# A change to a kernel

A Trainium2 kernel in raw Bass. Each change is traced through the code before it is run; then its result is given, and at the end why.

## The inputs

From the reference program:

~~~python
D_MODEL = 1024
BATCH = 1
SEQ = 128
DEPTH = 1
DEC_BATCH = 1
DEC_SEQ = 256
PAST_LEN = 128
GRID_W = 64
POOL_WIDTH = 512
POOL_GROUPS = 4
POOL_GROUP_DIM = POOL_WIDTH // POOL_GROUPS
POOL_WINDOWS = (2, 4, 8, 16)
MLSTM_HEADS = 4
MLSTM_HEAD_DIM = 128
MLSTM_WIDTH = MLSTM_HEADS * MLSTM_HEAD_DIM
MIX_WIDTH = POOL_WIDTH + MLSTM_WIDTH
N_DIR = 2
GATE_COLS = N_DIR * 2 * MLSTM_HEADS
IN_COLS = POOL_WIDTH + 4 * MLSTM_WIDTH + GATE_COLS
CHUNK = 64
N_EXPERTS = 64
TOP_K = 6
N_EXPERT_GROUPS = 8
TOPK_GROUPS = 4
EXPERT_DIM = 256
SHARED_DIM = 256
ROUTED_SCALE = 2.5
N_MOD = 6
EPS = 1e-6
kernel_name = "hybrid_pool_mlstm_moe_flow_step"
_drawn_inputs = setup_inputs
def setup_inputs(seed: int = 0) -> dict:
    key = jax.random.key(seed)
    ks = jax.random.split(key, 26)
    D = D_MODEL
    H, Dh = MLSTM_HEADS, MLSTM_HEAD_DIM
    def nrm(k, shape, s):
        return jax.random.normal(k, shape, jnp.float32) * s
    def gain(k):
        return 1.0 + nrm(k, (DEPTH, D), 0.05)
    b_i = nrm(ks[0], (DEPTH, N_DIR, 1, H), 0.1)
    b_f = 3.0 + 3.0 * jax.random.uniform(ks[1], (DEPTH, N_DIR, 1, H), jnp.float32)
    return {
        "x_prompt": nrm(ks[2], (BATCH, SEQ, D), 1.0),
        "x_sample": nrm(ks[3], (DEC_BATCH, DEC_SEQ, D), 1.0),
        "state_C": nrm(ks[4], (DEC_BATCH, DEPTH, N_DIR, H, Dh, Dh), 0.3),
        "state_n": nrm(ks[5], (DEC_BATCH, DEPTH, N_DIR, H, Dh), 0.3),
        "state_m": nrm(ks[6], (DEC_BATCH, DEPTH, N_DIR, H), 1.0),
        "c": nrm(ks[7], (DEC_BATCH, D), 1.0),
        "c_ctx": nrm(ks[8], (D,), 1.0),
        "w_ada": nrm(ks[9], (DEPTH, D, N_MOD * D), 0.5 * D ** -0.5),
        "b_ada": nrm(ks[10], (DEPTH, N_MOD * D), 0.1),
        "g_pre_mix": gain(ks[11]),
        "w_in": nrm(ks[12], (DEPTH, D, IN_COLS), D ** -0.5),
        "b_gate": jnp.concatenate([b_i, b_f], axis=2),
        "w_pool": nrm(ks[13], (DEPTH, POOL_GROUPS, POOL_GROUP_DIM, POOL_GROUP_DIM), POOL_GROUP_DIM ** -0.5),
        "pool_scale": 1.0 + nrm(ks[14], (DEPTH, POOL_WIDTH), 0.1),
        "w_out": nrm(ks[15], (DEPTH, MIX_WIDTH, D), MIX_WIDTH ** -0.5),
        "g_post_mix": gain(ks[16]),
        "g_pre_ffn": gain(ks[17]),
        "w_router": nrm(ks[18], (DEPTH, D, N_EXPERTS), D ** -0.5),
        "b_router": nrm(ks[19], (DEPTH, N_EXPERTS), 0.01),
        "w_expert_gu": nrm(ks[20], (DEPTH, N_EXPERTS, D, 2 * EXPERT_DIM), D ** -0.5),
        "w_expert_down": nrm(ks[21], (DEPTH, N_EXPERTS, EXPERT_DIM, D), EXPERT_DIM ** -0.5),
        "w_shared_gu": nrm(ks[22], (DEPTH, D, 2 * SHARED_DIM), D ** -0.5),
        "w_shared_down": nrm(ks[23], (DEPTH, SHARED_DIM, D), SHARED_DIM ** -0.5),
        "g_post_ffn": gain(ks[24]),
    }
def setup_inputs(seed=0):
    import zlib
    import numpy as np
    out = dict(_drawn_inputs(seed))
    spreads = {}
    factors = {'g_post_ffn': 4.048}
    for name, (base, spread) in spreads.items():
        noise = np.random.default_rng([zlib.crc32(name.encode()), seed]).standard_normal(out[name].shape)
        drawn = base * np.exp(spread * noise) if base else spread * noise
        out[name] = __import__('jax').numpy.asarray(drawn.astype(out[name].dtype))
    for name, factor in factors.items():
        out[name] = (out[name] * factor).astype(out[name].dtype)
    return out
~~~

## The kernel

This version passes the check below. Parts that the changes do not touch are left out, as marked.

~~~python
from contextlib import ExitStack
import numpy as np
import concourse.bass as bass
from concourse import mybir
P = 128
D = 1024
NC = D // P
T_CTX, T_LAT = 128, 256
T = T_CTX + T_LAT
NT = T // P
GRID_W = 64
WINDOWS = (2, 4, 8, 16)
H = 4
DH = 128
DV = DH + 1
MW = H * DH
NE = 64
NG = 8
TOPK = 6
TOPG = 4
F = 256
CAP = 64
EPS = 1e-6
ROUTED_SCALE = 2.5
# ... lines 25 to 37 stand in the diff
ALU = mybir.AluOpType
ACT = mybir.ActivationFunctionType
AX = mybir.AxisListType
C_IDENT = 0
C_TRI = C_IDENT + P
# ... lines 43 to 51 stand in the diff
    c[:, C_IDENT:C_IDENT + P] = np.eye(P)
    c[:, C_TRI:C_TRI + P] = i[:, None] < i[None, :]
# ... lines 54 to 62 stand in the diff
    for t in range(n):
        lo, hi = max(t - w // 2, 0), min(t + w - w // 2, n)
# ... lines 65 to 73 left out
class Chain:
    def __init__(self, engine, semaphore, count=0):
        self.engine, self.semaphore, self.count = engine, semaphore, count
    def add(self, instruction):
        instruction.then_inc(self.semaphore, 1)
        self.count = self.count + 1
    def wait(self):
        self.engine.wait_ge(self.semaphore, self.count)
    def link(self, instruction):
        self.add(instruction)
        self.wait()
def build_layer(nc, t_in, t_out):
    with ExitStack() as ctx:
        cursor = [(nc.sbuf_base + 31) // 32 * 32]
        def at(name, shape, offset, dt=F32):
            return nc.alloc_sbuf_tensor_at(name, shape, dt, offset=offset)
        def place(name, shape, dt=F32):
            n = int(np.prod(shape[1:])) * 4
            n = (n + 31) // 32 * 32
            o = cursor[0]
            cursor[0] += n
            return nc.alloc_sbuf_tensor_at(name, shape, dt, offset=o)
# ... lines 96 to 99 left out
        def sem(name):
            return ctx.enter_context(nc.semaphore(name))
        w_gu, w_dn, w_lo, tail = [], [], [], []
# ... lines 103 to 108 left out
        tT_lo = at("tT_lo", [P, NC, T], cursor[0], F32R)
        hT_at = cursor[0]
        hT = place("hT", [P, NC, T])
        w_hi = [at(f"w_hi{k}", [P, NC // 2, MW], tail[k], F32R) for k in range(2)]
# ... lines 113 to 132 stand in the diff
        g_in = at("g_in", [36, T], BC)
        g_lf = at("g_lf", [36, T], BC + 1536)
        g_t = at("g_t", [36, T], BC + 3072)
# ... lines 136 to 155 left out
        onehot = [at("onehot0", [P, NT, P], BC + 15360, F32R), at("onehot1", [P, NT, P], BC + 16896, F32R)]
        onehotT = [at("onehotT0", [P, NT, P], BC + 18432, F32R), at("onehotT1", [P, NT, P], Z + 24576, F32R)]
        posm = at("posm", [P, NT, NE], BC + 19968)
# ... lines 159 to 165 stand in the diff
        qT = at("qT", [P, H, T], Z + 12288)
        kT = at("kT", [P, H, T], Z + 18432)
        v1 = at("v1", [P, NT, H, DV], Z + 24576)
# ... lines 169 to 187 left out
        emask = at("emask", [P, NT, NE], R + 3136)
        top2 = at("top2", [P, NT * NG, 8], Z + 24576)
# ... lines 190 to 202 stand in the diff
        rden = small[:, 9:12]
        wsum = small[:, 12:15]
# ... lines 205 to 212 left out
        def bank(b, a=0, z=512):
            return psum[:, 512 * b + a:512 * b + z]
        x_in, ct_in, const_in = sem("x_in"), sem("ct_in"), sem("const_in")
        rows_in, gate_in, pool_in = sem("rows_in"), sem("gate_in"), sem("pool_in")
        state_in, router_in, grow2_in = sem("state_in"), sem("router_in"), sem("grow2_in")
        gu_in = [sem(f"gu_in{s}") for s in range(SLOTS)]
        dn_in = [sem(f"dn_in{s}") for s in range(SLOTS)]
        gu_used = [sem(f"gu_used{s}") for s in range(SLOTS)]
        dn_used = [sem(f"dn_used{s}") for s in range(SLOTS)]
# ... lines 222 to 228 left out
        abs_ready, soft_ready, scans_ready, w_ready, nat_ready = (
            sem("abs_ready"), sem("soft_ready"), sem("scans_ready"), sem("w_ready"), sem("nat_ready"))
        gT_done, gT_ready, em_ready, ktok_done, ktok_ready = (
            sem("gT_done"), sem("gT_ready"), sem("em_ready"), sem("ktok_done"), sem("ktok_ready"))
        w_hi_ready, w_lo_ready, half_used = sem("w_hi_ready"), sem("w_lo_ready"), sem("half_used")
        th_ready, tl_ready, mhi_ready = sem("th_ready"), sem("tl_ready"), sem("mhi_ready")
        dT_done, dT_ready, yp_done, yp_ready = sem("dT_done"), sem("dT_ready"), sem("yp_done"), sem("yp_ready")
        st_done, nm_done, masked, e_ready, p_ready = (
            sem("st_done"), sem("nm_done"), sem("masked"), sem("e_ready"), sem("p_ready"))
        pv_read, state_done = sem("pv_read"), sem("state_done")
        pv_done, nd_ready, unit_ready, kw_ready, c_ready = (
            sem("pv_done"), sem("nd_ready"), sem("unit_ready"), sem("kw_ready"), sem("c_ready"))
        yml_ready, mT_done, mT_ready, mods_out, mods_final = (
            sem("yml_ready"), sem("mT_done"), sem("mT_ready"), sem("mods_out"), sem("mods_final"))
        bc_in = [sem("bc_ctx_in"), sem("bc_lat_in")]
        wo_done, msq, tn_ready, x1_ready, xsq, hp_ready, hi_ready, lo_ready = (
            sem("wo_done"), sem("msq"), sem("tn_ready"), sem("x1_ready"), sem("xsq"), sem("hp_ready"),
            sem("hi_ready"), sem("lo_ready"))
        h2T_done, h2T_ready = sem("h2T_done"), sem("h2T_ready")
# ... lines 248 to 253 stand in the diff
        f_done, f_added = sem("f_done"), sem("f_added")
        oh_ready, gathered, hg_ready, wsl_ready = sem("oh_ready"), sem("gathered"), sem("hg_ready"), sem("wsl_ready")
        hgT_done, hgT_ready, ident_ready = sem("hgT_done"), sem("hgT_ready"), sem("ident_ready")
        ohT_done, ohT_ready, yhi_ready, y_ready = sem("ohT_done"), sem("ohT_ready"), sem("yhi_ready"), sem("y_ready")
        grow2_ready, gate_out, gate_rows_in, total_done, fsq, y_out = (
            sem("grow2_ready"), sem("gate_out"), sem("gate_rows_in"), sem("total_done"),
            sem("fsq"), sem("y_out"))
        mod_dram = nc.dram_tensor("mod_rows", [2, 12, 512], F32).ap()
        def rows_to_dram(engine, m, first, end, semaphore):
            engine.dma_start(mod_dram[m, first:end, :].rearrange("i (j x) -> j i x", j=4), modrow[m:m + 97:32, first:end, :])\
                .then_inc(semaphore, 16)
        def row_from_dram(engine, dst, m, first, semaphore):
# ... lines 266 to 272 left out
        w_egu = t_in["w_expert_gu"][0].rearrange("e (p c) n -> e p c n", c=NC)
        w_edn = t_in["w_expert_down"][0].rearrange("e (p j) n -> e p j n", j=2)
# ... lines 275 to 278 left out
        PRE = len(order) // SLOTS
# ... lines 280 to 290 left out
        def dn_base(s):
            return 1 if s == SLOTS - 1 else 0
# ... lines 293 to 324 left out
        def three(t, out, lhs, rhs, start, stop):
            t.matmul(out, lhs[0], rhs[0], start=start, stop=False)
# ... lines 327 to 333 stand in the diff
            first = T_CTX - 1 if tile == 0 else T - 1 - P * (tile - 1)
            last = first - P
            return slice(first, last if last >= 0 else None, -1)
        def blocks(d):
            return [(0, 0), (1, 1), (1, 2) if d == 0 else (2, 1), (2, 2)]
        def products(t, n):
# ... lines 340 to 353 left out
            for qs in range(NT):
                mine = [b for b in range(4) if bl[b][1] == qs]
                for b in mine:
# ... lines 357 to 362 stand in the diff
            for i in range(NT):
                src = t_in["x_prompt"][0] if i == 0 else t_in["x_sample"][0, P * (i - 1):P * i, :]
                sp.dma_start(x[:, i, :], src).then_inc(x_in, 16)
            for i, name in enumerate(order):
                s = i % SLOTS
                if i >= SLOTS:
                    sp.wait_ge(gu_used[s], i // SLOTS)
                sp.dma_start(w_gu[s][:, :, :], chunk_source(name)).then_inc(gu_in[s], 16)
                if name == "s":
                    wait_chunk(sp, "w1")
                    sp.dma_start(w_dn[s][:, :, :], w_sdn).then_inc(dn_in[s], 16)
            for e in range(SLOTS):
                sp.wait_ge(gu_used[e], PRE)
                sp.dma_start(w_gu[e][:, :, :], w_egu[e]).then_inc(gu_in[e], 16)
# ... lines 377 to 390 stand in the diff
                for half in range(2):
                    s = 2 * q + half
                    e = sp.value_load(table_e[0:1, bass.ds(jj * 4 + (NE + s), 1)], min_val=0, max_val=NE - 1)
                    sp.wait_ge(gu_used[s], jj + (PRE + NE // SLOTS))
                    sp.dma_start(w_gu[s][:, :, :], w_egu[bass.ds(e, 1)].rearrange("e p c n -> p (e c) n"))\
                        .then_inc(gu_in[s], 16)
                    sp.wait_ge(dn_used[s], jj + (NE // SLOTS + dn_base(s)))
                    sp.dma_start(w_dn[s][:, :, :], w_edn[bass.ds(e, 1)].rearrange("e p j n -> p (e j) n"))\
                        .then_inc(dn_in[s], 16)
# ... lines 400 to 413 left out
            for i in range(NT):
                sp.wait_ge(y_out, i + 1)
                dst = t_out[0][0] if i == 0 else t_out[1][0, P * (i - 1):P * i, :]
# ... lines 417 to 420 left out
        def _(a):
# ... lines 422 to 614 left out
            def actT_evac(count):
                a.wait_ge(aT_done, count)
# ... lines 617 to 626 left out
            def hgT_evac(p):
                for n in range(2):
# ... lines 629 to 662 stand in the diff
                a.nop()
# ... lines 664 to 671 left out
        def _(v):
# ... lines 673 to 675 left out
            own.wait()
# ... lines 677 to 765 left out
            def outputs(n):
# ... lines 767 to 779 left out
                for i in range(NT):
                    dst = hsum[:, i, DH * h:DH * (h + 1)]
# ... lines 782 to 798 left out
            def probabilities(n):
# ... lines 800 to 804 left out
                sa, sb = 2 * (h % 2), 2 * (h % 2) + 1
# ... lines 806 to 870 left out
            def sh_a(i):
                v.wait_ge(silu_ready, i + 1)
                if i:
                    v.wait_ge(aT_done, i)
                v.tensor_tensor(act[:, :, :].rearrange("s j q -> s q j"), sil[:, :].rearrange("s (q j) -> s q j", j=2),
                                bank(SH_BANK[i], F, 2 * F).rearrange("s (q j) -> s q j", j=2), ALU.mult)\
                    .then_inc(a_ready, 1)
# ... lines 878 to 919 left out
            def f_first(i):
                if i == 0:
                    v.wait_ge(out_sem, 32)
                for n in range(2):
                    if (i, n) != (NT - 1, 1):
                        v.wait_ge(f_done, 2 * i + n + 1)
                    else:
                        v.wait_ge(dn_used[SLOTS - 1], 1)
                    v.tensor_copy(f_acc[:, i, 512 * n:512 * (n + 1)], bank(5 + n)).then_inc(f_added, 1)
            sh_a(1)
            v.wait_ge(grow2_in, 32)
            v.tensor_tensor(modrow[:, 10:12, :], modrow[:, 10:12, :], grow[:, 0, :, :], ALU.mult).then_inc(grow2_ready, 1)
# ... lines 932 to 936 left out
            own.wait()
            own.link(v.tensor_copy(comb2[:, :, :, 0], comb[:, :, :]))
            own.link(v.tensor_tensor(comb2[:, :, :, 1], comb[:, :, :], comb2[:, :, :, 0].bitcast(F32), ALU.subtract))
            v.wait_ge(pos_done, 1)
# ... lines 941 to 1020 stand in the diff
            def f_add(p):
                for c in range(6):
                    i, n = divmod(c, 2)
                    v.wait_ge(f_done, p * 6 + (5 + c + 1))
# ... lines 1025 to 1049 stand in the diff
                own.link(v.tensor_tensor(hg[:, :, :].rearrange("p n x -> p (n x)"), bank(2 * i, 0, 1024),
                                         gate_rows[:, min(i, 1), :], ALU.mult))
# ... lines 1052 to 1061 left out
        def _(g):
# ... lines 1063 to 1101 left out
        def _(t):
# ... lines 1103 to 1167 left out
            for w in "qkvou":
# ... lines 1169 to 1175 left out
                if w == "v":
                    t.wait_ge(w_ready, 2)
                    t.wait_ge(nat_ready, 9)
                    for a_ in range(3):
                        for tile in range(NT):
                            col = T + 24 * a_ + 8 * tile
# ... lines 1182 to 1217 left out
            def scores(h):
                if h >= 2:
                    t.wait_ge(p_ready, 2 * (h - 1))
                sa, sb = 2 * (h % 2), 2 * (h % 2) + 1
# ... lines 1222 to 1334 left out
            for k in range(NT):
                ins = t.matmul(bank(3, NT * NE, NT * NE + NE), ones, emask[:, k, :], start=(k == 0), stop=(k == 2))
            ins.then_inc(pos_done, 1)
# ... lines 1338 to 1349 stand in the diff
                every = [(i, part) for i in range(NT) for part in (h_hi, h_lo)]
                for k in parts:
                    i, part = every[k]
# ... lines 1353 to 1361 left out
            def combine(p, c, par):
                i, n = divmod(c, 2)
                t.wait_ge(f_added, p * 6 + (c + 5))
                for part in (y_hi, y_lo):
# ... lines 1366 to 1387 stand in the diff
                gather(nxt, 0, (3, 4, 5))
                combine(p, 1, nxt)
                gather(nxt, 1, (0, 1, 2))
                combine(p, 2, nxt)
                gather(nxt, 1, (3, 4, 5))
                combine(p, 3, nxt)
                transposes(p + (NT + 1))
                combine(p, 4, nxt)
# ... lines 1396 to 1442 stand in the diff
                t.nop()
            def total_so_far(c):
# ... lines 1445 to 1452 left out
            def all_outputs(par):
                last_outputs(par, 0)
                total_so_far(3)
                last_outputs(par, 1)
# ... lines 1457 to 1470 stand in the diff
                all_outputs(1)
_INS = ["x_prompt", "x_sample", "state_C", "state_n", "state_m", "c", "c_ctx", "w_ada", "b_ada", "g_pre_mix", "w_in",
# ... lines 1473 to 1475 left out
def kernel(**inputs):
# ... lines 1477 to 1484 left out
    for key, a in arrays.items():
        t_in[key[3:]] = nc.dram_tensor(key, a.shape, mybir.dt.from_np(a.dtype), kind="ExternalInput").ap()
    t_out = [nc.dram_tensor(f"out_{i}", shape, F32, kind="ExternalOutput").ap() for i, shape in enumerate(_OUTS)]
# ... lines 1488 to 1490 left out
~~~

## The check

Each version is built for the chip and then run in the instruction-level simulator with its race detector on. The run must end, and the outputs must be finite and agree with the reference within bounds. A version can fail by a data race, a semaphore race, a deadlock, NaN or inf, wrong values, a read of memory that it has not written, or a refusal by the build. The simulator fills memory that was never written with NaN and refuses most reads of bytes that still belong to an earlier tile.

## Change 1, to the kernel above

~~~diff
--- before.py
+++ after.py
@@ -25,13 +25,53 @@
 NEG = -1e30
 BIG = 1e30
 FAR = 4096.0
-ROUNDS = T // CAP - 1
-N_OVER = (T * TOPK) // (CAP + 1) + 1
-N_OVER += N_OVER % 2
+BLOCK = 32
+SLOTS = 4
+FIXED = 4
+TRIPLES = 6
+SINGLES = 22
+FIRST_SINGLE = NE - SINGLES
+ROUNDS = -(-(T - BLOCK) // CAP)
+N_OVER = (T * TOPK) // (BLOCK + 1) + 1
+N_OVER += -N_OVER % 4
 N_TAB = NE + N_OVER + 2
-MAIN_PAIRS = NE // 2
 OVER_PAIRS = N_OVER // 2
-SLOTS = 4
+LIFT = float(1 << 20)
+def blocks_of(rank):
+    if rank < FIXED:
+        return 2
+    return 3 if rank < FIXED + TRIPLES else 1 if rank >= FIRST_SINGLE else 2
+def plan():
+    three = list(range(FIXED, FIXED + TRIPLES))
+    two = list(range(FIXED + TRIPLES, FIRST_SINGLE))
+    one = list(range(FIRST_SINGLE, NE))
+    wide = (SINGLES - TRIPLES) // 2
+    kinds = [("3+1", TRIPLES), ("2+1+1", wide), ("2+2", (len(two) - wide) // 2)]
+    total = sum(n for _, n in kinds)
+    where = sorted(((k + 0.5) / n, name) for name, n in kinds for k in range(n))
+    groups = [[(r, 2) for r in range(f, f + 2)] for f in range(0, FIXED, 2)]
+    for _, name in where:
+        if name == "3+1":
+            groups.append([(three.pop(0), 3), (one.pop(0), 1)])
+        elif name == "2+2":
+            groups.append([(two.pop(0), 2), (two.pop(0), 2)])
+        else:
+            groups.append([(two.pop(0), 2), (one.pop(0), 1), (one.pop(0), 1)])
+    assert not three and not two and not one and len(groups) == FIXED // 2 + total
+    out = []
+    for g in groups:
+        first, made = 0, []
+        for r, n in g:
+            assert n == blocks_of(r)
+            made.append((r, first, n))
+            first += n
+        assert first == 4
+        out.append(made)
+    return out
+PLAN = plan()
+GROUPS = len(PLAN)
+LOADS = [r for g in PLAN for r, _, _ in g]
+assert GROUPS % 2 == 0 and sorted(LOADS) == list(range(NE)) and LOADS[:FIXED] == list(range(FIXED))
 F32 = mybir.dt.float32
 F32R = mybir.dt.float32r
 I32 = mybir.dt.int32
@@ -43,9 +83,11 @@
 C_ONES = C_TRI + P
 C_MASK = C_ONES + P
 C_IOTA = C_MASK + 2 * P
-C_RANK = C_IOTA + NE
-C_ROUND = C_RANK + 1
-C_END = C_ROUND + ROUNDS
+C_RANK = C_IOTA + P
+C_INDEX = C_RANK + 1
+C_ROUND = C_INDEX + 1
+C_KEY = C_ROUND + ROUNDS
+C_END = C_KEY + NE
 def shape_constants():
     c = np.zeros((P, C_END), np.float32)
     i = np.arange(P)
@@ -54,9 +96,11 @@
     c[:, C_ONES:C_ONES + P] = 1.0
     c[:, C_MASK:C_MASK + P] = np.where(i[:, None] > i[None, :], NEG, 0.0)
     c[:, C_MASK + P:C_MASK + 2 * P] = np.where(i[:, None] < i[None, :], NEG, 0.0)
-    c[:, C_IOTA:C_IOTA + NE] = np.arange(NE)
+    c[:, C_IOTA:C_IOTA + P] = np.arange(P)
     c[:, C_RANK] = i + 1
-    c[:, C_ROUND:C_END] = CAP * np.arange(1, ROUNDS + 1) - FAR
+    c[:, C_INDEX] = i
+    c[:, C_ROUND:C_ROUND + ROUNDS] = CAP * np.arange(ROUNDS) - FAR
+    c[:, C_KEY:C_END] = -np.arange(NE) + LIFT * (np.arange(NE) < FIXED)
     return c
 def box(n, w):
     m = np.zeros((n, n))
@@ -113,20 +157,21 @@
         tT_hi = [at(f"tT_hi{k}", [P, NC // 2, T], tail[2 + k], F32R) for k in range(2)]
         const = place("const", [P, C_END])
         modrow = place("modrow", [P, 12, P])
-        ident_w = at("ident_w", [P, NT, P + 4], cursor[0] + 1024, F32R)
+        ident_w = at("ident_w", [P, NT, P + 8], cursor[0] + 1024, F32R)
         grow = place("grow", [P, 3, 2, P])
         w_router = place("w_router", [P, NC, NE])
         b_router = place("b_router", [P, NE])
         small = place("small", [P, 48])
+        table_e = at("table_e", [1, N_TAB + 2], cursor[0], I32)
         scT = place("scT", [P, NC, 32])
-        table_e = place("table_e", [1, N_TAB + 2], I32)
         BC = region(24576)
         Z = region(49152)
         assert cursor[0] <= nc.sbuf_usable_end, (cursor[0], nc.sbuf_usable_end)
         ident = const[:, C_IDENT:C_IDENT + P]
         tri = const[:, C_TRI:C_TRI + P]
         ones = const[:, C_ONES:C_ONES + P]
-        iota = const[:, C_IOTA:C_IOTA + NE]
+        iota = const[:, C_IOTA:C_IOTA + P]
+        experts = const[:, C_IOTA:C_IOTA + NE]
         def mask(d):
             return const[:, C_MASK + d * P:C_MASK + (d + 1) * P]
         xn = at("xn", [P, NT, D], BC)
@@ -159,7 +204,7 @@
         comb = at("comb", [P, NT, NE], BC + 20736)
         comb2 = at("comb2", [P, NT, NE, 2], BC + 21984, F32R)
         wsl = at("wsl", [P, 2], BC + 21536)
-        rank0 = at("rank0", [P, N_TAB], BC + 21568)
+        rank0 = at("rank0", [P, N_OVER + 2], BC + 21568)
         u_tok = at("u_tok", [P, NT, MW], Z)
         hsum = at("hsum", [P, NT, MW], Z)
         o_tok = at("o_tok", [P, NT, MW], Z + 6144)
@@ -190,13 +235,20 @@
         gext = at("gext", [P, NT, NG + 4], Z + 25344)
         gout = at("gout", [P, NT, NG + 4], Z + 25536)
         best = at("best", [P, NT, 8], Z + 25728)
-        flags = at("flags", [NE, ROUNDS, NE], Z + 26112)
-        index = at("index", [NE, ROUNDS, NE], Z + 27392)
-        match = at("match", [NE, ROUNDS, NE], Z + 28672)
-        match2 = at("match2", [NE, ROUNDS, NE], Z + 29952)
-        items = at("items", [NE, 8], Z + 31232)
-        diag_e = at("diag_e", [NE, NE], Z + 31264)
-        diag_r = at("diag_r", [NE, NE], Z + 31520)
+        flags = at("flags", [P, ROUNDS, NE], Z + 26112)
+        index = at("index", [P, ROUNDS, NE], Z + 27648)
+        match = at("match", [P, ROUNDS, NE], Z + 29184)
+        match2 = at("match2", [P, ROUNDS, NE], Z + 30720)
+        items = at("items", [P, 8], Z + 32256)
+        alloc = at("alloc", [P, NE], Z + 32288)
+        key = at("key", [P, NE], Z + 27648)
+        own_key = at("own_key", [NE, NE], Z + 27904)
+        beaten = at("beaten", [NE, NE], Z + 28160)
+        ranked = at("ranked", [NE, NE], Z + 28416)
+        diag_s = at("diag_s", [NE, NE], Z + 28672)
+        part = at("part", [P, NE], Z + 28928)
+        diag_e = at("diag_e", [P, N_OVER + 2], Z + 26112)
+        diag_r = at("diag_r", [P, N_OVER + 2], Z + 26624)
         sum_sq = small[:, 0:3]
         rstd = small[:, 3:6]
         den = small[:, 6:9]
@@ -248,6 +300,8 @@
         logit_done, prob_ready, emask_ready, pos_done, item_ready, tab_done, tab_ready = (
             sem("logit_done"), sem("prob_ready"), sem("emask_ready"), sem("pos_done"), sem("item_ready"),
             sem("tab_done"), sem("tab_ready"))
+        beaten_ready, rank_done, order_item_ready, order_done, order_ready = (
+            sem("beaten_ready"), sem("rank_done"), sem("order_item_ready"), sem("order_done"), sem("order_ready"))
         sh_gu_done = sem("sh_gu_done")
         silu_ready, a_ready, aT_done, actT_ready = (
             sem("silu_ready"), sem("a_ready"), sem("aT_done"), sem("actT_ready"))
@@ -327,7 +381,7 @@
             t.matmul(out, lhs[0], rhs[1], start=False, stop=False)
             return t.matmul(out, lhs[1], rhs[0], start=False, stop=stop)
         SH_BANK = [0, 2, 4]
-        STEPS = 7
+        STEPS = 8
         def natural(d, tile):
             if d == 0:
                 return slice(P * tile, P * tile + P)
@@ -357,6 +411,9 @@
                     ins = t.matmul(bank(6, DV * qs, DV * (qs + 1)), pt[:, b, :], v1[:, bl[b][0], h, :],
                                    start=(b == mine[0]), stop=(b == mine[-1]))
             ins.then_inc(pv_done, 1)
+        def load_wait(n):
+            return n % SLOTS, PRE + 1 + n // SLOTS
+        first_load = [sum(len(g) for g in PLAN[:k]) for k in range(GROUPS + 1)]
         block = ctx.enter_context(nc.Block())
         @block.sync
         def _(sp):
@@ -377,14 +434,16 @@
                 if dn_base(e):
                     sp.wait_ge(dn_used[e], dn_base(e))
                 sp.dma_start(w_dn[e][:, :, :], w_edn[e]).then_inc(dn_in[e], 16)
-            with sp.Fori(1, NE // SLOTS) as it:
-                for s in range(SLOTS):
-                    sp.wait_ge(gu_used[s], it + PRE)
-                    sp.dma_start(w_gu[s][:, :, :], w_egu[bass.ds(it * SLOTS + s, 1)].rearrange("e p c n -> p (e c) n"))\
-                        .then_inc(gu_in[s], 16)
-                    sp.wait_ge(dn_used[s], it + dn_base(s))
-                    sp.dma_start(w_dn[s][:, :, :], w_edn[bass.ds(it * SLOTS + s, 1)].rearrange("e p j n -> p (e j) n"))\
-                        .then_inc(dn_in[s], 16)
+            sp.wait_ge(order_ready, 1)
+            for n in range(FIXED, NE):
+                s = n % SLOTS
+                e = sp.value_load(table_e[0:1, LOADS[n]:LOADS[n] + 1], min_val=0, max_val=NE - 1)
+                sp.wait_ge(gu_used[s], PRE + n // SLOTS)
+                sp.dma_start(w_gu[s][:, :, :], w_egu[bass.ds(e, 1)].rearrange("e p c n -> p (e c) n"))\
+                    .then_inc(gu_in[s], 16)
+                sp.wait_ge(dn_used[s], n // SLOTS + dn_base(s))
+                sp.dma_start(w_dn[s][:, :, :], w_edn[bass.ds(e, 1)].rearrange("e p j n -> p (e j) n"))\
+                    .then_inc(dn_in[s], 16)
             sp.wait_ge(tab_ready, 1)
             n_pairs = sp.value_load(table_e[0:1, N_TAB:N_TAB + 1], min_val=0, max_val=OVER_PAIRS)
             def over_pair(jj, q):
@@ -629,34 +688,33 @@
                     a.wait_ge(hgT_done, p * 2 + (n + 1))
                     a.activation(hgT[:, 4 * n:4 * n + 4, :].rearrange("p c s -> p (c s)"), bank(n), ACT.Copy)\
                         .then_inc(hgT_ready, 1)
-            def pair(it, q):
-                p = it * 2 + q
-                sb = 2 * q + 1
-                a.wait_ge(gu_used[sb], it + (PRE + 1))
+            def group(p, s_last, loads):
+                a.wait_ge(gu_used[s_last], loads)
                 a.wait_ge(a_ready, p + NT)
                 a.activation(sil[:, :], bank(2, 0, F), ACT.Silu).then_inc(silu_ready, 1)
                 hg_evac(p + 1)
                 actT_evac(p + (NT + 1))
                 hgT_evac(p + 1)
-                a.wait_ge(dn_used[sb], it + (1 + dn_base(sb)))
+                a.wait_ge(dn_used[s_last], loads + (dn_base(s_last) - PRE))
                 a.activation(y_hi[:, :], bank(3, 0, 1024), ACT.Copy).then_inc(yhi_ready, 1)
             hg_evac(0)
             hgT_evac(0)
-            with a.Fori(0, MAIN_PAIRS // 2) as it:
-                for q in range(2):
-                    pair(it, q)
+            for k in range(GROUPS):
+                group(k, *load_wait(first_load[k + 1] - 1))
+            def over(jj, q):
+                group(jj * 2 + (GROUPS + q), 2 * q + 1, jj + (PRE + 1 + NE // SLOTS))
             a.wait_ge(tab_ready, 1)
             n_pairs = a.value_load(table_e[0:1, N_TAB:N_TAB + 1], min_val=0, max_val=OVER_PAIRS)
             with a.If(n_pairs > 0):
-                pair(MAIN_PAIRS // 2, 0)
+                over(0, 0)
             with a.Else():
                 a.nop()
             with a.If(n_pairs > 1):
-                pair(MAIN_PAIRS // 2, 1)
+                over(0, 1)
                 with a.Fori(1, OVER_PAIRS // 2) as jj:
                     for q in range(2):
                         with a.If(jj * 2 + q < n_pairs):
-                            pair(jj + MAIN_PAIRS // 2, q)
+                            over(jj, q)
                         with a.Else():
                             a.nop()
             with a.Else():
@@ -941,80 +999,98 @@
             ranks = bank(3, 0, NT * NE).rearrange("p (i e) -> p i e", i=NT)
             own.link(v.scalar_tensor_tensor(posm[:, :, :], ranks, 1.0, emask[:, :, :], ALU.add, ALU.mult))
             own.link(v.tensor_scalar(posm[:, :, :], posm[:, :, :], -1.0, None, ALU.add))
-            own.add(v.tensor_copy(table_e[0:1, 0:NE], const[0:1, C_IOTA:C_IOTA + NE]))
-            own.add(v.memset(rank0[:, 0:NE], 0.0))
-            own.wait()
-            def make_onehot(p, par):
+            counts = bank(3, NT * NE, NT * NE + NE)
+            own.link(v.scalar_tensor_tensor(key[:, :], counts, float(NE), const[:, C_KEY:C_END], ALU.mult, ALU.add))
+            own.link(v.tensor_tensor(own_key[:, :], key[0:NE, :], ident[0:NE, 0:NE], ALU.mult))
+            own.link(v.tensor_reduce(items[0:NE, 0:1], own_key[:, :], AX.X, ALU.add))
+            v.tensor_scalar(beaten[:, :], key[0:NE, :], items[0:NE, 0:1], None, ALU.is_lt).then_inc(beaten_ready, 1)
+            def slots_of(e, par, column, first, width, after=None):
+                own.add(v.tensor_copy(ident_w[:, :, P + 2 * column:P + 2 * column + 2],
+                                      comb2[:, :, bass.ds(e, 1), :].rearrange("p i o w -> p i (o w)")))
+                for i in range(NT):
+                    dst = onehot[par][:, i, first:first + width]
+                    if after is None:
+                        ins = v.tensor_scalar(dst, iota[:, 0:width], posm[:, i, bass.ds(e, 1)], None, ALU.is_equal)
+                    else:
+                        ins = v.tensor_scalar(dst, iota[:, 0:width], after, posm[:, i, bass.ds(e, 1)], ALU.add, ALU.is_equal)
+                    if i < NT - 1:
+                        own.add(ins)
+                return ins
+            def make_onehot(k):
+                for column, (r, first, n) in enumerate(PLAN[k]):
+                    e = r if r < FIXED else v.value_load(table_e[0:1, r:r + 1], min_val=0, max_val=NE - 1)
+                    ins = slots_of(e, k % 2, column, BLOCK * first, BLOCK * n)
+                    if column < len(PLAN[k]) - 1:
+                        own.add(ins)
+                ins.then_inc(oh_ready, 1)
+            def make_onehot_over(jj, q):
                 for half in range(2):
-                    item = p * 2 + half
-                    e = v.value_load(table_e[0:1, bass.ds(item, 1)], min_val=0, max_val=NE - 1)
-                    own.add(v.tensor_copy(ident_w[:, :, P + 2 * half:P + 2 * half + 2],
-                                          comb2[:, :, bass.ds(e, 1), :].rearrange("p i o w -> p i (o w)")))
-                    for i in range(NT):
-                        ins = v.tensor_scalar(onehot[par][:, i, CAP * half:CAP * (half + 1)], iota,
-                                              rank0[:, bass.ds(item, 1)], posm[:, i, bass.ds(e, 1)], ALU.add, ALU.is_equal)
-                        if (half, i) != (1, NT - 1):
-                            own.add(ins)
+                    item = jj * 4 + (2 * q + half)
+                    e = v.value_load(table_e[0:1, bass.ds(item + NE, 1)], min_val=0, max_val=NE - 1)
+                    ins = slots_of(e, q, half, CAP * half, CAP, rank0[:, bass.ds(item, 1)])
+                    if half == 0:
+                        own.add(ins)
                 ins.then_inc(oh_ready, 1)
-            def onehot_T(p, par):
+            def onehot_T(p, par, parts):
                 v.wait_ge(ohT_done, p + 1)
-                tiles = bank(2, 0, (P + 4) * NT).rearrange("p (i x) -> p i x", i=NT)
+                tiles = bank(2, 0, (P + 8) * NT).rearrange("p (i x) -> p i x", i=NT)
                 v.tensor_copy(onehotT[par][:, :, :], tiles[:, :, 0:P]).then_inc(ohT_ready, 1)
-                for half in range(2):
-                    q = slice(CAP * half, CAP * (half + 1))
-                    v.tensor_reduce(wsl[q, par:par + 1], tiles[q, :, P + 2 * half:P + 2 * half + 2], AX.XY, ALU.add)\
-                        .then_inc(wsl_ready, 1)
-            counts = bank(3, NT * NE, NT * NE + NE)[0:NE, :]
+                for column, (first, end) in enumerate(parts):
+                    q = slice(first, end)
+                    ins = v.tensor_reduce(wsl[q, par:par + 1], tiles[q, :, P + 2 * column:P + 2 * column + 2], AX.XY, ALU.add)
+                    if column < len(parts) - 1:
+                        own.add(ins)
+                ins.then_inc(wsl_ready, 1)
+            def parts_of(k):
+                return [(BLOCK * f, BLOCK * (f + n)) for _, f, n in PLAN[k]]
+            HALVES = [(0, CAP), (CAP, P)]
+            f_first(0)
+            sh_a(2)
+            make_onehot(0)
+            v.wait_ge(rank_done, 1)
+            ranks_of = bank(4, 0, NE)
+            own.link(v.scalar_tensor_tensor(ranked[:, :], ranks_of[0:NE, :], const[0:NE, C_INDEX:C_INDEX + 1],
+                                            experts[0:NE, :], ALU.is_equal, ALU.mult))
+            own.link(v.tensor_reduce(items[0:NE, 1:2], ranked[:, :], AX.X, ALU.add))
+            v.tensor_scalar(diag_s[:, :], ident[0:NE, 0:NE], items[0:NE, 1:2], None, ALU.mult).then_inc(order_item_ready, 1)
+            f_first(1)
+            onehot_T(0, 0, parts_of(0))
+            v.wait_ge(order_done, 1)
+            v.tensor_copy(table_e[0:1, 0:NE], bank(4, NE, 2 * NE)[0:1, :]).then_inc(order_ready, 1)
+            own.link(v.tensor_scalar(alloc[:, :], ranks_of, float(FIRST_SINGLE), -float(BLOCK), ALU.is_ge, ALU.mult))
+            own.link(v.tensor_scalar(part[:, :], ranks_of, float(FIXED + TRIPLES), float(BLOCK), ALU.is_lt, ALU.mult))
+            own.link(v.tensor_tensor(alloc[:, :], alloc[:, :], part[:, :], ALU.add))
+            own.link(v.tensor_scalar(part[:, :], ranks_of, float(FIXED), -float(BLOCK), ALU.is_lt, ALU.mult))
+            own.link(v.scalar_tensor_tensor(alloc[:, :], alloc[:, :], float(CAP), part[:, :], ALU.add, ALU.add))
+            own.link(v.tensor_tensor(part[:, :], counts, alloc[:, :], ALU.subtract))
             for r in range(ROUNDS):
-                own.add(v.tensor_scalar(flags[:, r, :], counts, float(CAP * (r + 1)), None, ALU.is_gt))
+                own.add(v.tensor_scalar(flags[:, r, :], part[:, :], float(CAP * r), None, ALU.is_gt))
             own.wait()
             fl = flags[:, :, :].rearrange("p r e -> p (r e)")
             ix = index[:, :, :].rearrange("p r e -> p (r e)")
             own.link(v.tensor_tensor_scan(ix, fl, fl, 0.0, ALU.add, ALU.bypass))
             mt = match[:, :, :].rearrange("p r e -> p (r e)")
-            own.link(v.scalar_tensor_tensor(mt, ix, const[0:NE, C_RANK:C_RANK + 1], fl, ALU.is_equal, ALU.mult))
-            f_first(0)
-            sh_a(2)
-            make_onehot(0, 0)
-            f_first(1)
-            onehot_T(0, 0)
+            own.link(v.scalar_tensor_tensor(mt, ix, const[:, C_RANK:C_RANK + 1], fl, ALU.is_equal, ALU.mult))
             own.link(v.tensor_tensor(match2[:, :, :], match[:, :, :],
-                                     const[0:NE, C_IOTA:C_IOTA + NE].unsqueeze(1).broadcast_to([NE, ROUNDS, NE]), ALU.mult))
+                                     experts.unsqueeze(1).broadcast_to([P, ROUNDS, NE]), ALU.mult))
             own.link(v.tensor_reduce(items[:, 0:1], match2[:, :, :].rearrange("p r e -> p (r e)"), AX.X, ALU.add))
-            own.link(v.tensor_tensor(match2[:, :, :], match[:, :, :],
-                                     const[0:NE, C_ROUND:C_END].unsqueeze(2).broadcast_to([NE, ROUNDS, NE]), ALU.mult))
+            own.link(v.tensor_tensor(match2[:, :, :], alloc[:, :].unsqueeze(1).broadcast_to([P, ROUNDS, NE]),
+                                     const[:, C_ROUND:C_ROUND + ROUNDS].unsqueeze(2).broadcast_to([P, ROUNDS, NE]), ALU.add))
+            own.link(v.tensor_tensor(match2[:, :, :], match2[:, :, :], match[:, :, :], ALU.mult))
             own.link(v.tensor_reduce(items[:, 1:2], match2[:, :, :].rearrange("p r e -> p (r e)"), AX.X, ALU.add))
             own.link(v.tensor_scalar(items[:, 1:2], items[:, 1:2], FAR, None, ALU.add))
-            own.add(v.tensor_scalar(diag_e[:, :], ident[0:NE, 0:NE], items[:, 0:1], None, ALU.mult))
-            v.tensor_scalar(diag_r[:, :], ident[0:NE, 0:NE], items[:, 1:2], None, ALU.mult).then_inc(item_ready, 1)
-            v.wait_ge(tab_done, 1)
-            own.add(v.tensor_copy(table_e[0:1, NE:N_TAB], bank(4, 0, N_TAB - NE)[0:1, :]))
-            own.add(v.tensor_copy(rank0[:, NE:N_TAB], bank(4, NE, NE + N_TAB - NE)))
-            own.link(v.tensor_scalar(match[0:1, 0, 0:OVER_PAIRS], const[0:1, C_IOTA:C_IOTA + OVER_PAIRS], 2.0,
-                                     index[0:1, ROUNDS - 1, NE - 1:NE], ALU.mult, ALU.is_lt))
-            own.link(v.tensor_reduce(items[0:1, 2:3], match[0:1, 0, 0:OVER_PAIRS], AX.X, ALU.add))
-            by_parity = match[0:1, 0, 0:OVER_PAIRS + OVER_PAIRS % 2].rearrange("p (n two) -> p two n", two=2)
-            own.link(v.tensor_reduce(items[0:1, 3:5], by_parity, AX.X, ALU.add))
-            own.link(v.tensor_tensor(items[0:1, 3:4], items[0:1, 3:4], items[0:1, 4:5], ALU.subtract))
-            own.link(v.tensor_copy(table_e[0:1, N_TAB + 1:N_TAB + 2], items[0:1, 3:4]))
-            v.tensor_copy(table_e[0:1, N_TAB:N_TAB + 1], items[0:1, 2:3]).then_inc(tab_ready, 1)
-            v.wait_ge(tab_ready, 1)
-            own.wait()
+            own.add(v.tensor_scalar(diag_e[:, :], ident[:, 0:N_OVER + 2], items[:, 0:1], None, ALU.mult))
+            v.tensor_scalar(diag_r[:, :], ident[:, 0:N_OVER + 2], items[:, 1:2], None, ALU.mult).then_inc(item_ready, 1)
             f_first(2)
-            count0 = own.count
-            def pair(it, q):
-                p = it * 2 + q
-                own.count = it * (2 * STEPS) + (count0 + q * STEPS)
-                v.wait_ge(ohT_done, p + 1)
-                make_onehot(p + 1, (q + 1) % 2)
+            def group_output(p, par):
                 v.wait_ge(silu_ready, p + (NT + 1))
                 v.wait_ge(aT_done, p + NT)
-                v.wait_ge(wsl_ready, p * 2 + 2)
+                v.wait_ge(wsl_ready, p + 1)
                 v.scalar_tensor_tensor(act[:, :, :].rearrange("s j q -> s q j"), sil[:, :].rearrange("s (q j) -> s q j", j=2),
-                                       wsl[:, q:q + 1], bank(2, F, 2 * F).rearrange("s (q j) -> s q j", j=2),
+                                       wsl[:, par:par + 1], bank(2, F, 2 * F).rearrange("s (q j) -> s q j", j=2),
                                        ALU.mult, ALU.mult).then_inc(a_ready, 1)
                 f_add(p)
-                onehot_T(p + 1, (q + 1) % 2)
+            def low_y(p):
                 v.wait_ge(yhi_ready, p + 1)
                 v.wait_ge(y_ready, p + 1)
                 v.tensor_tensor(y_lo[:, :], bank(3, 0, 1024), y_hi[:, :].bitcast(F32), ALU.subtract).then_inc(y_ready, 1)
@@ -1025,25 +1101,62 @@
                     v.wait_ge(f_added, p * 6 + (c + 1))
                     dst = f_acc[:, i, 512 * n:512 * (n + 1)]
                     v.tensor_tensor(dst, dst, bank(5 + n), ALU.add).then_inc(f_added, 1)
-            with v.Fori(0, MAIN_PAIRS // 2) as it:
-                for q in range(2):
-                    pair(it, q)
+            def over_table():
+                v.wait_ge(tab_done, 1)
+                own.add(v.tensor_copy(table_e[0:1, NE:N_TAB], bank(4, 2 * NE, 2 * NE + N_OVER + 2)[0:1, :]))
+                own.add(v.tensor_copy(rank0[:, :], bank(4, 256, 256 + N_OVER + 2)))
+                own.wait()
+            def over_count():
+                own.link(v.tensor_scalar(match[0:1, 0, 0:OVER_PAIRS], const[0:1, C_IOTA:C_IOTA + OVER_PAIRS], 2.0,
+                                         index[0:1, ROUNDS - 1, NE - 1:NE], ALU.mult, ALU.is_lt))
+                own.link(v.tensor_reduce(items[0:1, 2:3], match[0:1, 0, 0:OVER_PAIRS], AX.X, ALU.add))
+                by_parity = match[0:1, 0, 0:OVER_PAIRS].rearrange("p (n two) -> p two n", two=2)
+                own.link(v.tensor_reduce(items[0:1, 3:5], by_parity, AX.X, ALU.add))
+                own.link(v.tensor_tensor(items[0:1, 3:4], items[0:1, 3:4], items[0:1, 4:5], ALU.subtract))
+                own.link(v.tensor_copy(table_e[0:1, N_TAB + 1:N_TAB + 2], items[0:1, 3:4]))
+                v.tensor_copy(table_e[0:1, N_TAB:N_TAB + 1], items[0:1, 2:3]).then_inc(tab_ready, 1)
+                v.wait_ge(tab_ready, 1)
+            for k in range(GROUPS):
+                v.wait_ge(ohT_done, k + 1)
+                if k + 1 < GROUPS:
+                    make_onehot(k + 1)
+                else:
+                    make_onehot_over(0, 0)
+                if k == 0:
+                    over_table()
+                group_output(k, k % 2)
+                onehot_T(k + 1, (k + 1) % 2, parts_of(k + 1) if k + 1 < GROUPS else HALVES)
+                low_y(k)
+                if k == 0:
+                    over_count()
+            count0 = own.count
+            def over(jj, q):
+                p = jj * 2 + (GROUPS + q)
+                own.count = jj * (2 * STEPS) + (count0 + q * STEPS)
+                v.wait_ge(ohT_done, p + 1)
+                if q == 0:
+                    make_onehot_over(jj, 1)
+                else:
+                    make_onehot_over(jj + 1, 0)
+                group_output(p, q)
+                onehot_T(p + 1, (q + 1) % 2, HALVES)
+                low_y(p)
             n_pairs = v.value_load(table_e[0:1, N_TAB:N_TAB + 1], min_val=0, max_val=OVER_PAIRS)
             with v.If(n_pairs > 0):
-                pair(MAIN_PAIRS // 2, 0)
+                over(0, 0)
             with v.Else():
                 v.nop()
             with v.If(n_pairs > 1):
-                pair(MAIN_PAIRS // 2, 1)
+                over(0, 1)
                 with v.Fori(1, OVER_PAIRS // 2) as jj:
                     for q in range(2):
                         with v.If(jj * 2 + q < n_pairs):
-                            pair(jj + MAIN_PAIRS // 2, q)
+                            over(jj, q)
                         with v.Else():
                             v.nop()
             with v.Else():
                 v.nop()
-            own.count = n_pairs * STEPS + (count0 + STEPS * MAIN_PAIRS)
+            own.count = n_pairs * STEPS + count0
             v.wait_ge(gate_rows_in, 32)
             def gated(i):
                 v.wait_ge(fsq, i + 1)
@@ -1338,12 +1451,18 @@
             t.wait_ge(prob_ready, 1)
             sh_down(0)
             transposes(2)
+            t.wait_ge(beaten_ready, 1)
+            t.wait_ge(a_ready, 3)
+            t.matmul(bank(4, 0, NE), ones[0:NE, :], beaten[:, :], start=True, stop=True).then_inc(rank_done, 1)
             sh_down(1)
             transposes(3)
             sh_down(2)
-            def onehot_T(par):
+            t.wait_ge(order_item_ready, 1)
+            t.matmul(bank(4, NE, 2 * NE), ones[0:NE, :], diag_s[:, :], start=True, stop=True).then_inc(order_done, 1)
+            def onehot_T(par, owners):
+                width = P + 2 * owners
                 for i in range(NT):
-                    ins = t.matmul(bank(2, (P + 4) * i, (P + 4) * (i + 1)), onehot[par][:, i, :], ident_w[:, i, :],
+                    ins = t.matmul(bank(2, (P + 8) * i, (P + 8) * i + width), onehot[par][:, i, :], ident_w[:, i, 0:width],
                                    start=True, stop=True)
                 ins.then_inc(ohT_done, 1)
             def gather(par, n, parts):
@@ -1366,22 +1485,32 @@
                     ins = t.matmul(bank(5 + n), onehotT[par][:, i, :], part[:, 512 * n:512 * (n + 1)],
                                    start=(part is y_hi), stop=(part is y_lo))
                 ins.then_inc(f_done, 1)
-            def pair(it, q):
-                p = it * 2 + q
-                slots = (2 * q, 2 * q + 1)
+            def tiles_of(group_slots, width):
+                made = []
+                for s, first, end in group_slots:
+                    for col in range(first, end, width):
+                        made.append((s, slice(col, col + width), col + width == end))
+                return made
+            def over_rows():
+                t.wait_ge(item_ready, 1)
+                t.matmul(bank(4, 2 * NE, 2 * NE + N_OVER + 2), ones, diag_e[:, :], start=True, stop=True)
+                t.matmul(bank(4, 256, 256 + N_OVER + 2), ones, diag_r[:, :], start=True, stop=True).then_inc(tab_done, 1)
+            def group(p, par, group_slots, gu_loads, width, next_owners=2, after_gu=None):
+                tiles = tiles_of(group_slots, width)
                 t.wait_ge(hgT_ready, p * 2 + 2)
-                t.wait_ge(wsl_ready, p * 2 + 2)
-                for s in slots:
-                    t.wait_ge(gu_in[s], it * 16 + 16 * (PRE + 1))
+                t.wait_ge(wsl_ready, p + 1)
+                for (s, _, _), loads in zip(group_slots, gu_loads):
+                    t.wait_ge(gu_in[s], loads * 16)
                 for c in range(NC):
-                    for half, s in enumerate(slots):
-                        rows = slice(CAP * half, CAP * (half + 1))
+                    for s, rows, last in tiles:
                         ins = t.matmul(bank(2)[rows, :], hgT[:, c, rows], w_gu[s][:, c, :],
-                                       start=(c == 0), stop=(c == NC - 1), tile_position=(0, CAP * half))
-                        if c == NC - 1:
+                                       start=(c == 0), stop=(c == NC - 1), tile_position=(0, rows.start))
+                        if c == NC - 1 and last:
                             ins.then_inc(gu_used[s], 1)
+                if after_gu is not None:
+                    after_gu()
                 t.wait_ge(oh_ready, p + 2)
-                nxt = (q + 1) % 2
+                nxt = (par + 1) % 2
                 t.wait_ge(y_ready, p + 1)
                 gather(nxt, 0, (0, 1, 2))
                 combine(p, 0, nxt)
@@ -1396,47 +1525,49 @@
                 gathered_T(p + 1, 0)
                 combine(p, 5, nxt)
                 gathered_T(p + 1, 1)
-                onehot_T(nxt)
+                onehot_T(nxt, next_owners)
                 t.wait_ge(actT_ready, p + (NT + 1))
-                for s in slots:
-                    t.wait_ge(dn_in[s], it * 16 + 16 * (1 + dn_base(s)))
+                for (s, _, _), loads in zip(group_slots, gu_loads):
+                    t.wait_ge(dn_in[s], (loads + (dn_base(s) - PRE)) * 16)
                 for n in range(2):
                     for j in range(2):
-                        for half, s in enumerate(slots):
-                            rows = slice(CAP * half, CAP * (half + 1))
+                        for s, rows, last in tiles:
                             ins = t.matmul(bank(3 + n)[rows, :], actT[:, j, rows], w_dn[s][:, j, 512 * n:512 * (n + 1)],
-                                           start=(j == 0), stop=(j == 1), tile_position=(0, CAP * half))
-                            if n == 1 and j == 1:
+                                           start=(j == 0), stop=(j == 1), tile_position=(0, rows.start))
+                            if n == 1 and j == 1 and last:
                                 ins.then_inc(dn_used[s], 1)
             t.wait_ge(hi_ready, NT)
             t.wait_ge(lo_ready, NT)
             t.wait_ge(oh_ready, 1)
             t.wait_ge(a_ready, 2)
             t.wait_ge(ident_ready, 1)
-            onehot_T(0)
+            onehot_T(0, len(PLAN[0]))
             for n in range(2):
                 gather(0, n, range(6))
             for n in range(2):
                 gathered_T(0, n)
-            t.wait_ge(item_ready, 1)
-            t.matmul(bank(4, 0, NE), ones[0:NE, :], diag_e[:, :], start=True, stop=True)
-            t.matmul(bank(4, NE, 2 * NE), ones[0:NE, :], diag_r[:, :], start=True, stop=True).then_inc(tab_done, 1)
-            with t.Fori(0, MAIN_PAIRS // 2) as it:
-                for q in range(2):
-                    pair(it, q)
+            for k in range(GROUPS):
+                where = [load_wait(first_load[k] + m) for m in range(len(PLAN[k]))]
+                group_slots = [(s, BLOCK * f, BLOCK * (f + n)) for (s, _), (_, f, n) in zip(where, PLAN[k])]
+                group(k, k % 2, group_slots, [loads for _, loads in where],
+                      2 * BLOCK if all(n == 2 for _, _, n in PLAN[k]) else BLOCK,
+                      len(PLAN[k + 1]) if k + 1 < GROUPS else 2, over_rows if k == 0 else None)
+            def over(jj, q):
+                loads = jj + (PRE + 1 + NE // SLOTS)
+                group(jj * 2 + (GROUPS + q), q, [(2 * q, 0, CAP), (2 * q + 1, CAP, P)], [loads, loads], CAP)
             t.wait_ge(tab_ready, 1)
             n_pairs = t.value_load(table_e[0:1, N_TAB:N_TAB + 1], min_val=0, max_val=OVER_PAIRS)
             odd = t.value_load(table_e[0:1, N_TAB + 1:N_TAB + 2], min_val=0, max_val=1)
             with t.If(n_pairs > 0):
-                pair(MAIN_PAIRS // 2, 0)
+                over(0, 0)
             with t.Else():
                 t.nop()
             with t.If(n_pairs > 1):
-                pair(MAIN_PAIRS // 2, 1)
+                over(0, 1)
                 with t.Fori(1, OVER_PAIRS // 2) as jj:
                     for q in range(2):
                         with t.If(jj * 2 + q < n_pairs):
-                            pair(jj + MAIN_PAIRS // 2, q)
+                            over(jj, q)
                         with t.Else():
                             t.nop()
             with t.Else():
@@ -1457,14 +1588,14 @@
                 total_so_far(4)
                 total_so_far(5)
                 last_outputs(par, 2)
-            t.wait_ge(f_added, n_pairs * 6 + (6 * MAIN_PAIRS + 6))
-            t.wait_ge(hgT_ready, n_pairs * 2 + (2 * MAIN_PAIRS + 2))
+            t.wait_ge(f_added, n_pairs * 6 + (6 * GROUPS + 6))
+            t.wait_ge(hgT_ready, n_pairs * 2 + (2 * GROUPS + 2))
             total_so_far(0)
             total_so_far(1)
-            t.wait_ge(wsl_ready, n_pairs * 2 + (2 * MAIN_PAIRS + 2))
+            t.wait_ge(wsl_ready, n_pairs + (GROUPS + 1))
             total_so_far(2)
-            t.wait_ge(ohT_ready, n_pairs + (MAIN_PAIRS + 1))
-            t.wait_ge(y_ready, n_pairs + (MAIN_PAIRS + 1))
+            t.wait_ge(ohT_ready, n_pairs + (GROUPS + 1))
+            t.wait_ge(y_ready, n_pairs + (GROUPS + 1))
             with t.If(odd > 0):
                 all_outputs(0)
             with t.Else():
~~~

### Trace

1. Hunks in order.
 - Constants: BLOCK, PLAN, ROUNDS, N_OVER, N_TAB.
 - const: iota becomes 128 wide, with INDEX, ROUND and KEY columns.
 - ident_w is 136 wide; table_e lies on scT; rank0 has 74 columns; the Z+26112 scratch is redrawn.
 - Five new semaphores; STEPS 7 to 8; load_wait and first_load.
 - SP loads experts in table order.
 - ACT: `group` and `over`.
 - DVE: ranking, allocation, overflow table, unrolled groups.
 - PE: rank and order matmuls in bank 4, 32-wide or 64-wide column tiles, new final counts.

2. Constants. ROUNDS = ceil(352/64) = 6. N_OVER = 2304//33 + 1 = 70, raised to 72; N_TAB = 138; OVER_PAIRS = 36. Doubles are ranks 10..41 (32), wide = 8, and the kinds are 6, 8 and 12, so GROUPS = 28. Loads: 4 + 12 + 24 + 24 = 64. The asserts hold.

3. Bytes. C_END goes from 710 to 840, so const grows by 512 once padded, and table_e gives back 416: net 96 bytes. The total cannot be formed from the printed lines. ident_w spans 1024..2656 of grow's 3072, clear of `grow[:, 0]`. rank0 ends at 21568+296 = 21864, below 21984. In Z: flags 26112..27648, index to 29184, match to 30720, match2 to 32256, items to 32288, alloc to 32544. The old scratch ended at 31776; whether a left-out tensor lies above it is not shown. onehotT1 ends at exactly 26112.

4. Do the overlays destroy live bytes? key to part lie in index. beaten is read by PE before `rank_done`, diag_s before `order_done`, and DVE waits on both. part is consumed by flags, then `own.wait()` precedes the scan that writes index. diag_e and diag_r lie on flags after the linked match. `index[0:1, ROUNDS - 1, NE - 1:NE]` is untouched until over_count. These close. table_e covers the first 560 bytes of scT's partition 0; its first write follows the router results.

5. Ranking. key = 64*count - e, plus 2^20 for e < 4; all exact in fp32. beaten[p,e] is 1 when p beats e, and its column sum is e's rank. Experts 0..3 hold ranks 0..3 in some order, yet the code uses e = r for them; all four get 64 slots, so the order does not matter. alloc by rank: <4 gives 64+32-32 = 64; 4..9 gives 96; 10..41 gives 64; 42 and up gives 32. This matches PLAN.

6. Overflow. The start is alloc + 64r, or FAR when unmatched. Items reach 72, so 128 partitions are needed and used. Last prefetch: jj+1 = 18, items 72 and 73, inside 74 columns; table index 137 < 138. over_rows writes bank 4 columns 128..202 and 256..330, matching the reads. by_parity has 36 columns, even.

7. Does DVE read table_e before it is written? No `v.wait_ge(order_ready, 1)` appears. make_onehot(1) uses fixed ranks 2 and 3. The first value_load comes in make_onehot(2) at k=1, after over_count's `v.wait_ge(tab_ready, 1)`. The Trainium skill gives VectorE's queue as strict FIFO, and the table write sits before the instruction that raises tab_ready. The passing diag_e, signalled through item_ready on the next instruction, rests on the same fact. SP waits on order_ready itself.

8. Slots. load_wait(4) = (0, PRE+2). SP reloads after gu_used[0] >= PRE+1 and dn_used >= 1 + base; PE's dn wait is (loads + base - PRE)*16. Group 2 starts at load 4. A middle triple of loads n..n+2 needs uses n-4..n-2 and, through SP order, dn use n-5: all in earlier groups. Last load 63: slot 3, PRE+16; overflow starts at PRE+17. No cycle.

9. Tiles. "3+1" runs 32-wide tiles at 0, 32, 64, 96; "2+1+1" likewise; pairs run 64-wide. Each accumulates in its own quadrants; the skill's PSUM page says first_mm clears only the bank and quadrants written. Only an owner's last tile increments gu_used or dn_used, and the last owner's is last in PE order. DVE reductions start at 0, 64 or 96.

10. STEPS: one overflow onehot adds 4 + 3, and onehot_T adds 1: 8. wsl_ready now rises once per group, so the final waits n_pairs + 29 agree. In onehot_T, 136*3 = 408 fits bank 2, and only written owner columns are read.

11. Do the new PE waits form a ring? PE: sh_down(0), transposes(2), beaten_ready, a_ready 3, rank. DVE: beaten, f_first(0), sh_a(2) needing aT_done 2, then rank_done. Each is supplied earlier. Next: order_item_ready precedes f_first(1), and PE's order matmul follows sh_down(2). order_done then precedes item_ready, awaited only in group 0. f_first(2) precedes combine(0,1)'s wait for 6. Closed.

12. PSUM lifetimes. sh_a(2) uses bank 4; a_ready 3 covers it. ranks_of (bank 4) and counts (bank 3) are now read by DVE after onehot_T(0), while PE is running `gather(0, n, range(6))` and gathered_T. Could gather write banks 3 or 4? Its matmul line is left out, so the question stays open. Bank 3's first printed new write is group 0's down product, behind oh_ready 2, which DVE raises after reading counts. over_rows writes bank 4 behind item_ready; over_table reads before a_ready 4, which the down product needs through actT. On the printed lines these are ordered.

13. Operands: `counts - alloc` has one PSUM input; all starts agree. The unrolled value_loads number 60 on SP and about 60 on DVE; whether registers suffice is not stated.

14. Forecast: arithmetic, counters and slot rotation close. The riskiest access is DVE's late read of banks 3 and 4, closed among printed writers by oh_ready 2 and item_ready, with gather's bank unseen. Should it fail, a race there comes first. A pass is expected.

Verdict before the run: it passes the check (chance of passing: 66 in 100).

### Result

The version passed the check. It also gave the right result on a Trainium2 chip.

## Why change 1 passed

A near version read memory that it had not written, or went out of bounds:

~~~text
RuntimeError: Attempt to read data for sbuf tensor ident_w_70 (id: 27) accessed memory that's potentially conflicting with
  - grow_71 (line 139, 
~~~

From that version to this one:

~~~diff
--- before.py
+++ after.py
@@ -1460,7 +1460,8 @@
             t.wait_ge(order_item_ready, 1)
             t.matmul(bank(4, NE, 2 * NE), ones[0:NE, :], diag_s[:, :], start=True, stop=True).then_inc(order_done, 1)
-            def onehot_T(par):
+            def onehot_T(par, owners):
+                width = P + 2 * owners
                 for i in range(NT):
-                    ins = t.matmul(bank(2, (P + 8) * i, (P + 8) * (i + 1)), onehot[par][:, i, :], ident_w[:, i, :],
+                    ins = t.matmul(bank(2, (P + 8) * i, (P + 8) * i + width), onehot[par][:, i, :], ident_w[:, i, 0:width],
                                    start=True, stop=True)
                 ins.then_inc(ohT_done, 1)
@@ -1495,5 +1496,5 @@
                 t.matmul(bank(4, 2 * NE, 2 * NE + N_OVER + 2), ones, diag_e[:, :], start=True, stop=True)
                 t.matmul(bank(4, 256, 256 + N_OVER + 2), ones, diag_r[:, :], start=True, stop=True).then_inc(tab_done, 1)
-            def group(p, par, group_slots, gu_loads, width, after_gu=None):
+            def group(p, par, group_slots, gu_loads, width, next_owners=2, after_gu=None):
                 tiles = tiles_of(group_slots, width)
                 t.wait_ge(hgT_ready, p * 2 + 2)
@@ -1525,5 +1526,5 @@
                 combine(p, 5, nxt)
                 gathered_T(p + 1, 1)
-                onehot_T(nxt)
+                onehot_T(nxt, next_owners)
                 t.wait_ge(actT_ready, p + (NT + 1))
                 for (s, _, _), loads in zip(group_slots, gu_loads):
@@ -1541,5 +1542,5 @@
             t.wait_ge(a_ready, 2)
             t.wait_ge(ident_ready, 1)
-            onehot_T(0)
+            onehot_T(0, len(PLAN[0]))
             for n in range(2):
                 gather(0, n, range(6))
@@ -1550,5 +1551,6 @@
                 group_slots = [(s, BLOCK * f, BLOCK * (f + n)) for (s, _), (_, f, n) in zip(where, PLAN[k])]
                 group(k, k % 2, group_slots, [loads for _, loads in where],
-                      2 * BLOCK if all(n == 2 for _, _, n in PLAN[k]) else BLOCK, over_rows if k == 0 else None)
+                      2 * BLOCK if all(n == 2 for _, _, n in PLAN[k]) else BLOCK,
+                      len(PLAN[k + 1]) if k + 1 < GROUPS else 2, over_rows if k == 0 else None)
             def over(jj, q):
                 loads = jj + (PRE + 1 + NE // SLOTS)
~~~

`ident_w` is now `[P, NT, P + 8]` and lies on `grow`, at `cursor[0] + 1024`. Of its owner columns, only those in use are ever written: `slots_of` fills `P + 2 * column` and the next column. A two-owner group therefore fills columns 128 to 131. A three-owner group adds 132 and 133, and no printed line writes 134 or 135. In unwritten columns the bytes are still `grow`'s.

Two lines keep the read inside what was written: `width = P + 2 * owners` and the operand `ident_w[:, i, 0:width]`. The owner count is that of the group whose one-hot is being transposed: `len(PLAN[0])` first, then `len(PLAN[k + 1])`, and 2 for overflow. PE reads after `oh_ready`, so `slots_of` has written those columns.

The near version read `ident_w[:, i, :]`, all 136 columns. Its message names `ident_w_70` in conflict with `grow_71`, which fits columns 132 to 135 at the first `onehot_T(0)`, where `PLAN[0]` has two owners. The message does not name the instruction, so that call is likely rather than shown.

The deciding rule is the check's own: most reads of bytes that still belong to another tile are refused, and this matmul operand's was. In the near version the extra products would land in PSUM columns that `onehot_T` on the DVE does not reduce for that group, so harm on a chip looks unlikely; not run.

The trace in hindsight. The forecast was right. Step 10 touched the deciding point in one clause, "only written owner columns are read", without quoting `width` or recounting columns 132 to 135. Step 3 checked `ident_w` only against `grow[:, 0]`.

Step 6 is false in "Items reach 72, so 128 partitions are needed": 2304 // 33 gives at most 69 items, padded to 72, and the diagonals use 74 columns, which 64 partitions could not hold. Step 8 is false for a triple in "through SP order, dn use n-5": that fits only its first gate load; the third waits behind dn use n-3, and its own dn load needs n-2. Both lie in earlier groups.

Steps 3, 12 and 13 left space, gather's bank and registers open; the pass settles them for this build and run.

To carry over. When a shared operand tile is widened for a case that only some groups use, and it overlays another tensor, count for each group which columns have been written and check that every full-width read, matmul operands included, stops there.
